# A change to a kernel

A Trainium2 kernel in raw Bass. Each change is traced through the code before it is run; then its result is given, and at the end why.

## The inputs

From the reference program:

~~~python
D_MODEL = 2048
BATCH = 1
SEQ = 512
DEPTH = 1
D_MIX = D_MODEL
NSA_HEADS = 8
NSA_KV_HEADS = 2
NSA_GROUP = NSA_HEADS // NSA_KV_HEADS
NSA_HEAD_DIM = 128
NSA_WIDTH = NSA_HEADS * NSA_HEAD_DIM
NSA_KV_WIDTH = NSA_KV_HEADS * NSA_HEAD_DIM
CMP_BLOCK = 32
CMP_STRIDE = 16
SLC_BLOCK = 64
SLC_TOP_N = 16
WINDOW = 512
SLC_QBLK = 64
WIN_QBLK = 128
RWKV_WIDTH = D_MIX - NSA_WIDTH
RWKV_HEAD_DIM = 64
RWKV_HEADS = RWKV_WIDTH // RWKV_HEAD_DIM
DECAY_LORA = 64
AAA_LORA = 64
SHIFT_COLS = 3 * RWKV_WIDTH + DECAY_LORA + AAA_LORA
NUM_BUCKETS = 32
MAX_DISTANCE = 1024
NORM_EPS = 1e-6
RWKV_GN_EPS = 64e-5
COL_Q = NSA_WIDTH
COL_KV = 6 * NSA_KV_WIDTH
COL_GATE = 3 * NSA_HEADS
COL_ZA = NSA_WIDTH
COL_ZB = RWKV_WIDTH
IN_COLS = COL_Q + COL_KV + COL_GATE + COL_ZA + SHIFT_COLS + COL_ZB
DEPTH_2 = 2
CHUNK = 64
Q_BLOCK = 128
N_MIXERS = 2
EPS = 1e-6
A_HEADS = 16
A_NOPE = 128
A_ROPE = 64
A_QK = A_NOPE + A_ROPE
A_V = 128
A_Q_LORA = 512
A_KV_LORA = 512
A_WIDTH = A_HEADS * A_V
def setup_inputs(seed=0):
    out = dict(first_inputs(seed))
    for name, value in second_inputs(seed + 1).items():
        if name != "x":
            out[name + "_2"] = value
    return out
def setup_inputs(seed=0):
    import zlib
    import numpy as np
    out = dict(_drawn_inputs(seed))
    spreads = {}
    factors = {'cmp_pos_k': 8.0,
     'rwkv_ln_b': 3.672,
     'a_norm_2': 8.0,
     'a_q_norm_2': 8.0,
     'a_kv_norm_2': 8.0,
     'a_q_gain_2': 8.0,
     'a_k_gain_2': 8.0,
     'b_norm_2': 4.89,
     'b_q_gain_2': 8.0,
     'b_k_gain_2': 8.0,
     'b_lambda_q2_2': 36.07,
     'b_lambda_k2_2': 9.693,
     'b_subln_2': 178.058,
     'b_lambda_q1_2': 2.824,
     'b_lambda_k1_2': 5.071}
    for name, (base, spread) in spreads.items():
        noise = np.random.default_rng([zlib.crc32(name.encode()), seed]).standard_normal(out[name].shape)
        drawn = base * np.exp(spread * noise) if base else spread * noise
        out[name] = __import__('jax').numpy.asarray(drawn.astype(out[name].dtype))
    for name, factor in factors.items():
        out[name] = (out[name] * factor).astype(out[name].dtype)
    return out
~~~

## The kernel

This version passes the check below. Parts that the changes do not touch are left out, as marked.

~~~python
from contextlib import ExitStack, contextmanager
import numpy as np
import concourse.bass as bass
from concourse import mybir
F32 = mybir.dt.float32
F32R = mybir.dt.float32r
I32 = mybir.dt.int32
ALU = mybir.AluOpType
ACT = mybir.ActivationFunctionType
AX = mybir.AxisListType.X
P = 128
T = 512
# ... lines 13 to 281 left out
def norm(k, n, gain, src=None, dst=0, add=False, ahead=None, prefetch=None):
# ... lines 283 to 289 left out
    with nc.Block() as block:
# ... lines 291 to 308 left out
        if ahead is not None:
            @block.sync
            def _(sp):
                for i in range(2):
                    j = (k.nt + i) % 2
                    sp.wait_ge(k.w_split, k.nt + i + 1)
                    for to, frm in ahead(k.WRAW[j], i):
# ... lines 316 to 462 left out
def layer1_tiles(st, w):
# ... lines 464 to 478 left out
    first = len(order)
# ... lines 480 to 484 left out
    return order, first
# ... lines 486 to 498 left out
def nsa(k, st, tiles, ntile, res_out):
# ... lines 500 to 531 left out
    h_mm, c_c, s_s, hb, o_mm, o_c = (k.sem("cmp_" + x) for x in ("hidden", "const", "sigmoid", "silu", "out", "copied"))
# ... lines 533 to 556 left out
    with nc.Block() as block:
# ... lines 558 to 725 left out
        def _(act):
# ... lines 727 to 732 left out
            def sigmoid(t):
                kind, c, _ = tiles[t]
                act.wait_ge(st.s_used, 2 * t + 2)
                bank = B[FBK[t % 2]]
                if kind == "gates":
                    A(TM[0:NGATE, :], bank[0:NGATE, :], ACT.Sigmoid).then_inc(a_sig, 1)
                    return
                h = c - ZA0
                if h >= 2:
                    act.wait_ge(s_out, h - 1)
                A(Z[:, h % 2, :], bank[:, :], ACT.Sigmoid).then_inc(a_sig, 1)
# ... lines 744 to 767 left out
            for t in range(SET):
# ... lines 769 to 774 left out
                if t == where[G0]:
                    sigmoid(t)
# ... lines 777 to 779 left out
            for n in range(NALL):
# ... lines 781 to 785 left out
                if t is not None and tiles[t][0] == "za":
                    sigmoid(t)
# ... lines 788 to 792 left out
        def _(dve):
            V = nc.vector
            TTn, STT, TS = V.tensor_tensor, V.scalar_tensor_tensor, V.tensor_scalar
            def evac(t):
                kind, c, _ = tiles[t]
                dve.wait_ge(st.s_used, 2 * t + 2)
                bank = B[FBK[t % 2]][:, :]
                if kind == "cmp":
                    out = KV[t // 2][:, t % 2, :]
                elif kind == "keys":
                    out = KK[:, (c - KS0) // 4, c % 2, :]
                elif kind == "values":
                    n = 2 * ((c - VS0) // 4) + c % 2
                    if n >= 2:
                        dve.wait_ge(v_t, n - 1)
                    out = EV[:, n % 2, :]
                elif kind == "query":
                    h = c - Q0
                    if h >= 2:
                        dve.wait_ge(s_mm, NI * (h - 1))
                    elif h == 0:
                        dve.wait_ge(h_mm, 2)
                    out = Q[:, h % 2, :]
                elif kind == "feature":
                    m = features.index(t)
                    if m >= 2:
                        dve.wait_ge(ev_out[m % 2], 16 * (m // 2))
                    else:
                        dve.wait_ge(v_t, 4)
                    out = EV[:, m % 2, :]
                else:
                    dve.wait_ge(a_sig, sigmoids.index(t) + 1)
                    if kind == "gates":
                        V.tensor_copy(TM[0:NGATE, :], TM[0:NGATE, :]).then_inc(evac_d, 1)
                    else:
                        z = Z[:, (c - ZA0) % 2, :]
                        TTn(z, bank, z, ALU.mult).then_inc(evac_d, 1)
                    return
                V.tensor_copy(out, bank).then_inc(evac_d, 1)
# ... lines 832 to 906 left out
            for t in range(SET):
                for u in (2 * t, 2 * t + 1):
                    st.split_low(dve, u + 3)
                evac(t)
# ... lines 911 to 915 left out
            for n in range(NALL):
# ... lines 917 to 922 left out
                if t is not None:
                    evac(t)
# ... lines 925 to 934 left out
        self.n = {e: len(names) for e, names in order.items()}
        self.next = dict.fromkeys(order, 0)
    def wait(self, eng, i, *steps):
        for s in steps if i >= 0 else ():
            e, name = s.split(".")
            eng.wait_ge(self.sem[e], i * self.n[e] + self.order[e][name])
    def did(self, instruction, e, name):
        assert self.order[e][name] == self.next[e] % self.n[e] + 1, (e, name, self.next[e] % self.n[e])
        self.next[e] += 1
        instruction.then_inc(self.sem[e], 1)
def rwkv(k, st, tiles, first, OU):
    nc, d = k.nc, k.d
    room = Room(k, 8 * T)
    take = room.take
    def chunks(n):
        return take(n * T).rearrange("p (n c f) -> p n c f", n=n, f=CH)
    AR = take(2 * T).rearrange("p (j t) -> p j t", t=T)
    TOK = chunks(5)
    BON2 = [take(T) for _ in range(2)]
    WC2 = [take(NCH) for _ in range(2)]
    TW = take(T)
    W2 = take(P)
    GTI, HB, ST = (take(T).rearrange("p (c f) -> p c f", f=CH) for _ in range(3))
    flat = take(3 * (T + 1))
    IN = flat.rearrange("p (n t) -> p n t", t=T + 1)
    M = take(3 * T).rearrange("p (n t) -> p n t", t=T)
    LW, AS, KK, SQN, L = (take(T) for _ in range(5))
    DT, RB = L, SQN
    EW, EWI, EWP = (flat[:, n * T:(n + 1) * T] for n in range(3))
    X = take(T).rearrange("p (c f) -> p c f", f=CH)
    SQ = take(T)
    VB = SQ
    Z = take(T)
    GB = take(4 * T).rearrange("p (c j f) -> p c j f", j=4, f=CH)
    TT = take(2 * T).rearrange("p (h j c f) -> p h j c f", h=2, j=2, f=CH)
    P1TA = take(2 * T).rearrange("p (c j f) -> p c j f", j=2, f=CH)
    LOT = [x.rearrange("p (c f) -> p c f", f=CH) for x in (take(T), take(T))]
    RQ = take(4 * 2 * TB).rearrange("p (n b e) -> p n b e", n=4, e=2)
    OMK = take(NPAIR)
    QT, Y = take(T), take(T)
    EV = room.tiles(2)
    NL = len(LEVELS)
    C, B = k.c, k.PSB
    DECAY = -float(np.exp(-0.5))
    HC = NCH // 2
    heads, halves, levels = range(2), range(2), range(1, NL)
    A_, B_, K_, V_ = 1, 2, 3, 4
    N = Marks(k, "rwkvp",
              pe=["zw", "za", "ss", "rk", "tV", "tB", "tK", "tA", "bs"],
              act=["sgw", "sga", "sqk", "root", "rb", "ew", "ewi", "ewp", "am", "tokV", "tokB", "tokK", "tokA"],
              dve=["z0", "dr", "mr", "dk", "mk", "dv", "mv", "nmax", "nrec", "scan", "lp", "kn", "ba", "bt", "kp", "kt", "at", "rt", "bo", "wc", "bon"])
    G = Marks(k, "rwkvg", pe=["g0", "g1", "g2", "g3", "lm"], dve=["gb0", "gb1", "gb2", "gb3", "t0a", "tt0a", "t0b"])
    S = Marks(k, "rwkvs",
              pool=[f"lot{l}" for l in levels],
              pe=[f"{x}{h}{l}" for l in levels[:-1] for x in "xt" for h in halves] + ["uv"] + [f"{x}{h}{NL - 1}" for x in "xt" for h in halves] + ["pt0", "pt1", "gt0", "h0", "gt1", "h1", "q", "y"] + [f"s{c}" for c in range(1, NCH - 1)] + ["yf"],
              act=[f"xc{h}{l}" for l in levels for h in halves] + ["uvc", "ptc0", "ptc1"],
              dve=[f"ta{h}{l}" for l in levels for h in halves] + ["gti", "hb", "qt"] + [f"su{c}" for c in range(1, NCH - 1)])
    E = Marks(k, "rwkvy", pe=["cen", "var", "vt"], act=["yy", "sqy", "yc", "vsqrt", "vb", "xh"], dve=["ve", "vrec", "yn", "yb", "yz", "xl"])
    w_in, w_m, w_t, col_zero = k.sem("rwkv_lora_in"), k.sem("rwkv_lora_mixed"), k.sem("rwkv_lora_tanh"), k.sem("rwkv_col_zero")
    ld, z_in = k.sem("rwkv_in"), k.sem("rwkv_z_in")
    s_store = [k.sem(f"rwkv_stored{j}") for j in range(2)]
# ... lines 996 to 1003 stand in the diff
    assert first + PRE + sum(NT) == len(tiles)
    where = {c: t for t, (_, c, _) in enumerate(tiles)}
    sigmoids = [t for t in range(first, len(tiles)) if tiles[t][0] == "zb"]
    def unit(i, j):
        return 2 * (first + PRE + sum(NT[:i])) + j if j < 2 * NT[i] else None
    def tile(i, j):
        return first + PRE + sum(NT[:i]) + j if j < NT[i] else None
    def stored(eng, t):
        m = t - first
        eng.wait_ge(s_store[m % 2], 16 * (m // 2) + 16)
    def blk(b):
        return slice(b * P, (b + 1) * P)
    def rows(e):
        return slice(64 * e, 64 * e + 64)
    def tok(c):
        return slice(c * CH, (c + 1) * CH)
    def lev(n, c=NCH):
        return C("lev", n * CH, (n + 1) * CH).unsqueeze(1).broadcast_to([P, c, CH])
    def eye(c):
        return C("eye").unsqueeze(1).broadcast_to([P, c, CH])
    with nc.Block() as block:
        @block.sync
        def _(sp):
            sp.dma_start(IN[:, 0, 1:T + 1], k.PROJ[WA0, :, :]).then_inc(w_in, 16)
            sp.wait_ge(w_m, 2)
            def load(i):
                N.wait(sp, i - 1, "pe.bs", "dve.wc")
                for c0 in (R0, K0, V0):
                    if where[c0 + i] >= first:
                        stored(sp, where[c0 + i])
                for n, c0 in enumerate((R0, K0, V0)):
                    sp.dma_start(IN[:, n, 1:T + 1], k.PROJ[c0 + i, :, :]).then_inc(ld, 16)
                for e, w in ((0, "rwkv_w2"), (1, "rwkv_a2")):
                    sp.dma_start(W2[rows(e), :], d[w][0, :, i * P:(i + 1) * P]).then_inc(ld, 16)
            def gate(i):
                E.wait(sp, i - 1, "dve.xl")
                if 1 <= i <= NPAIR - KEPT:
                    sp.wait_ge(o_spill, 32 * i)
                stored(sp, where[ZB0 + i])
                sp.dma_start(Z, k.PROJ[ZB0 + i, :, :]).then_inc(z_in, 16)
            def store(t):
                sp.wait_ge(evac_d, t - first + 1)
                m = (t - first) % 2
                sp.dma_start(k.PROJ[tiles[t][1], :, :], EV[:, m, :]).then_inc(s_store[m], 16)
            def spill(i):
                E.wait(sp, i, "dve.xl")
                for x, buf in enumerate((SQ, Z)):
                    sp.dma_start(k.MIXD[x][NPAIR + i, :, :], buf).then_inc(o_spill, 16)
            load(0)
            for u in range(2 * first, 2 * (first + PRE)):
                st.load(sp, u + 4)
                if u % 2 == 0 and u > 2 * first:
                    store(u // 2 - 1)
            store(first + PRE - 1)
            for i in range(NPAIR):
                if i + 1 < NPAIR:
                    load(i + 1)
                for j in range(4):
                    if unit(i, j) is not None:
                        st.load(sp, unit(i, j) + 4)
                    if j == 0 and i and tile(i - 1, 1) is not None:
# ... lines 1065 to 1083 left out
            for m in range(2):
                sp.wait_ge(s_store[m], 16 * ((len(tiles) - first + 1 - m) // 2))
# ... lines 1086 to 1096 left out
        def _(pe):
# ... lines 1098 to 1109 left out
            def piece(i, j):
# ... lines 1111 to 1114 left out
                if u % 2 == 0 and j % 2 == 0 and t > first:
                    pe.wait_ge(evac_d, t - first)
                st.matmuls(pe, u, B[FBK], k.XHT, k.XLT, 8 * (u % 2), u % 2 == 0, u % 2 == 1, j % 2)
            def out_half(n, part):
                i = NPAIR - 1
                if part == 0:
                    if n == 0:
                        pe.wait_ge(xa_back, 32)
                        pe.wait_ge(evac_d, len(tiles) - first)
# ... lines 1124 to 1126 left out
            def ahead(j):
                u = 2 * first + j
                if j % 2 == 0 and j:
                    pe.wait_ge(evac_d, j // 2)
                st.matmuls(pe, u, B[FBK], k.XHT, k.XLT, 8 * (u % 2), u % 2 == 0, u % 2 == 1)
# ... lines 1132 to 1207 left out
            def increments(i):
                for h in halves:
                    S.wait(pe, i, f"act.ptc{h}")
                    if h == 0:
                        S.wait(pe, i, f"dve.ta1{NL - 1}")
                    cs = range(HC * h, HC * h + HC)
                    S.did(each(cs, lambda c, e: mm(B[2][rows(e), tok(c)], P1TA[rows(e), c, 1, :], TOK[rows(e), B_, c, :], start=True, stop=True)), "pe", f"gt{h}")
                    def one(c, e, n):
                        if n:
                            return mm(B[3][rows(e), tok(c)], TOK[rows(e), B_, c, :], P1TA[rows(e), c, 0, :], start=False, stop=True)
                        return mm(B[3][rows(e), tok(c)], TOK[rows(e), K_, c, :], TOK[rows(e), V_, c, :], start=True, stop=False)
                    S.did(both(cs, one), "pe", f"h{h}")
            def outputs(i):
                S.did(each(range(NCH), lambda c, e: mm(B[0][rows(e), tok(c)], P1TA[rows(e), c, 1, :], GB[rows(e), c, 1, :], start=True, stop=True)), "pe", "q")
                E.wait(pe, i - 1, "dve.ve")
                def one(c, e, n):
                    if n:
                        return mm(B[5][rows(e), tok(c)], TOK[rows(e), V_, c, :], GB[rows(e), c, 3, :], start=False, stop=False)
                    return mm(B[5][rows(e), tok(c)], P1TA[rows(e), c, 0, :], GB[rows(e), c, 1, :], start=(c == 0), stop=False)
                S.did(both(range(NCH), one), "pe", "y")
            def state(i, c):
                S.wait(pe, i, "dve.hb" if c == 1 else f"dve.su{c - 1}")
                prev = HB[:, 0, :] if c == 1 else ST[:, c, :]
                S.did(each((c,), lambda c, e: mm(B[1][rows(e), 0:CH], GTI[rows(e), c, :], prev[rows(e), :], start=True, stop=True)), "pe", f"s{c}")
            def from_state(i):
                S.wait(pe, i, "dve.qt", f"dve.su{NCH - 2}")
                def one(c, e):
                    st = HB[rows(e), 0, :] if c == 1 else ST[rows(e), c, :]
                    return mm(B[5][rows(e), tok(c)], st, QT[rows(e), tok(c)], start=False, stop=(c == NCH - 1))
                S.did(each(range(1, NCH), one), "pe", "yf")
            def centred(i):
                E.wait(pe, i, "act.yy")
                if i + 1 < NPAIR:
                    N.wait(pe, i + 1, "dve.bon")
                else:
                    S.wait(pe, i, "act.uvc")
                E.did(mm(B[7][:, :], C("cen"), Y, start=True, stop=True), "pe", "cen")
            def variances(i):
                E.wait(pe, i, "act.sqy")
                for b in range(TB):
                    last = mm(B[5][:, 2 * b:2 * b + 2], SQ[:, blk(b)], C("cmask"), start=True, stop=True)
                E.did(last, "pe", "var")
            def out_roots(i):
                E.wait(pe, i, "act.vb")
                if i + 2 < NPAIR:
                    N.wait(pe, i + 2, "dve.nmax")
                E.wait(pe, i - 1, "dve.yn")
                for b in range(TB):
                    last = nc.tensor.transpose(B[6][:, blk(b)], VB[:, blk(b)], C("ident"))
                E.did(last, "pe", "vt")
            ahead(1)
            decays(0, 0)
            ahead(2)
            decays(0, 1)
            key_sums(0)
            ahead(3)
            key_roots(0)
            ahead(4)
            values_turned(0)
            bs_turned(0)
            ks_turned(0)
# ... lines 1269 to 1279 stand in the diff
                piece(i, 1)
                for l in levels:
                    products(i, l)
                    if l > 1:
                        piece(i, l)
                    if not more and l in (2, 4):
                        out_half(0, l // 2 - 1)
                    sums(i, l)
                    if l == 4:
                        value_scores(i)
                    if l == 1 and tail:
                        centred(i - 1)
                    if l in (2, 3) and more:
                        decays(i + 1, l - 2)
                    if l == 3 and tail:
                        variances(i - 1)
                    if l == 4 and more:
                        key_sums(i + 1)
                solved(i)
                piece(i, 6)
                increments(i)
                outputs(i)
                state(i, 1)
                if tail:
                    out_roots(i - 1)
                if more:
                    key_roots(i + 1)
                state(i, 2)
                if more:
                    values_turned(i + 1)
                state(i, 3)
                state(i, 4)
                if more:
                    bs_turned(i + 1)
                state(i, 5)
                state(i, 6)
                piece(i, 7)
                if more:
                    ks_turned(i + 1)
                    as_turned(i + 1)
                from_state(i)
                if more:
                    bonus_sums(i + 1)
                    for g in range(4):
                        gram(i + 1, g)
                    lower(i + 1)
            out_half(1, 0)
            centred(NPAIR - 1)
            out_half(1, 1)
            variances(NPAIR - 1)
            out_half(2, 0)
            out_roots(NPAIR - 1)
            out_half(2, 1)
            for part in range(2):
                out_half(3, part)
        @block.scalar
        def _(act):
            A = nc.scalar.activation
            act.wait_ge(w_m, 2)
            A(TW[0:64, :], TW[0:64, :], ACT.Tanh).then_inc(w_t, 1)
            def gates(i, e):
# ... lines 1341 to 1351 left out
            def sigmoid(t):
                if t is None or tiles[t][0] != "zb":
                    return
                m = t - first
                act.wait_ge(st.s_used, 2 * t + 2)
                if m >= 2:
                    act.wait_ge(s_store[m % 2], 16 * (m // 2))
                A(EV[:, m % 2, :], B[FBK][:, :], ACT.Sigmoid).then_inc(a_sig, 1)
# ... lines 1360 to 1363 left out
                N.did(A(SQN, M[:, 1, :], ACT.Square, scale=k.prm("k_k", i)), "act", "sqk")
            def root(i):
                N.wait(act, i, "dve.nmax")
                N.did(A(RQ[:, 1, :, :], RQ[:, 0, :, :], ACT.Sqrt), "act", "root")
            def wide(ap):
                return ap.unsqueeze(3).broadcast_to([P, TB, 2, CH])
            def spread(i):
                N.wait(act, i, "dve.nrec", "pe.ss")
                N.did(A(RB.rearrange("p (b e f) -> p b e f", b=TB, e=2), wide(RQ[:, 0, :, :]), ACT.Copy), "act", "rb")
            def exps(i):
                N.wait(act, i, "dve.lp")
                N.did(A(EW, L, ACT.Exp, scale=DECAY), "act", "ew")
                N.did(A(EWI, L, ACT.Exp, scale=-DECAY), "act", "ewi")
                N.did(A(EWP, EWP, ACT.Exp, scale=DECAY), "act", "ewp")
                N.wait(act, i, "act.ewi", "act.sga")
                N.did(A(L, AS, ACT.Identity, scale=k.prm("k_a", i), bias=OMK[:, i:i + 1]), "act", "am")
            def token_major(i, n, x):
                N.wait(act, i, "pe.t" + x)
                S.wait(act, i - 1, "pe.y")
                N.did(A(TOK[:, n, :, :], B[6 if x in "AB" else 7][:, :].rearrange("p (c f) -> p c f", f=CH), ACT.Copy), "act", "tok" + x)
            def out_copy(i):
                S.wait(act, i, "pe.yf")
                E.wait(act, i - 1, "act.xh", "dve.xl")
                E.did(A(Y, B[5][:, :], ACT.Copy), "act", "yy")
            def out_squares(i):
                E.wait(act, i, "pe.cen")
                E.wait(act, i - 1, "pe.vt")
                if 1 <= i <= NPAIR - KEPT:
                    act.wait_ge(o_spill, 32 * i)
                E.did(A(SQ, B[7][:, :], ACT.Square), "act", "sqy")
                E.did(A(Y, B[7][:, :], ACT.Copy), "act", "yc")
            def out_root(i):
                E.wait(act, i, "dve.ve")
                E.did(A(RQ[:, 3, :, :], RQ[:, 2, :, :], ACT.Sqrt), "act", "vsqrt")
            def out_spread(i):
                E.wait(act, i, "dve.vrec", "pe.var")
                E.did(A(VB.rearrange("p (b e f) -> p b e f", b=TB, e=2), wide(RQ[:, 2, :, :]), ACT.Copy), "act", "vb")
            def high(i):
                E.wait(act, i, "dve.yz")
                if i < NPAIR - KEPT:
                    E.wait(act, i, "pe.vt")
                    x = r32(SQ)
                else:
                    act.wait_ge(st.s_used, NU)
                    x = k.XH[:, i + NPAIR, :]
                E.did(A(x, Y, ACT.Copy), "act", "xh")
            def ahead(j):
                st.split_high(act, 2 * first + j + 3)
            ahead(0)
            gates(0, 0)
            ahead(1)
            gates(0, 1)
            squares(0)
            ahead(2)
            root(0)
            spread(0)
            ahead(3)
            exps(0)
            token_major(0, V_, "V")
            ahead(4)
            token_major(0, B_, "B")
# ... lines 1425 to 1433 stand in the diff
                    out_copy(i - 1)
                for l in levels:
                    for h in halves:
                        S.wait(act, i, f"pe.x{h}{l}")
                        if l == 1:
                            S.wait(act, i - 1, f"pe.t{h}{NL - 1}")
                        S.did(A(X[:, HC * h:HC * h + HC, :], B[h][:, 0:HC * CH].rearrange("p (c f) -> p c f", f=CH), ACT.Copy), "act", f"xc{h}{l}")
                    if l in (1, 2, 4):
                        split(i, l // 2)
                    if l == 2 and not more:
                        st.split_high(act, W0 + 3)
                    if l == 2 and tail:
                        out_squares(i - 1)
                    if l in (3, 4) and more:
                        gates(i + 1, l - 3)
                    if l == 3:
                        sigmoid(tile(i, 0))
                    if l == 4 and more:
                        squares(i + 1)
                S.wait(act, i, "pe.uv")
                S.wait(act, i - 1, "pe.pt1")
                S.did(A(TOK[:, 0, :, :], B[7][:, :].rearrange("p (c f) -> p c f", f=CH), ACT.Copy), "act", "uvc")
                if tail:
                    out_root(i - 1)
                if more:
                    root(i + 1)
                for h in halves:
                    S.wait(act, i, f"pe.pt{h}")
                    S.wait(act, i - 1, "pe.y")
                    S.did(A(P1TA[:, HC * h:HC * h + HC, :, :], B[h][:, :].rearrange("p (c j f) -> p c j f", j=2, f=CH), ACT.Copy), "act", f"ptc{h}")
                split(i, 3)
                if tail:
                    out_spread(i - 1)
                if more:
                    spread(i + 1)
                    exps(i + 1)
                    token_major(i + 1, V_, "V")
                if tail:
                    high(i - 1)
                if more:
                    token_major(i + 1, B_, "B")
                    token_major(i + 1, K_, "K")
                    token_major(i + 1, A_, "A")
                sigmoid(tile(i, 1))
            i = NPAIR - 1
            out_copy(i)
            out_squares(i)
            out_root(i)
            out_spread(i)
            st.split_high(act, W0 + 4)
            high(i)
            st.split_high(act, W0 + 5)
        @block.vector
        def _(dve):
            V = nc.vector
            TTn, STT, TS = V.tensor_tensor, V.scalar_tensor_tensor, V.tensor_scalar
            V.memset(IN[:, 0, 0:1], 0.0).then_inc(col_zero, 1)
            dve.wait_ge(w_in, 16)
            dve.wait_ge(col_zero, 1)
            TTn(M[:, 0, :], IN[:, 0, 0:T], IN[:, 0, 1:T + 1], ALU.subtract).then_inc(w_m, 1)
            dve.wait_ge(w_m, 1)
# ... lines 1495 to 1598 left out
                E.did(TS(RQ[:, 2, :, :], B[5][:, 0:2 * TB].rearrange("p (b e) -> p b e", e=2), 1.0 / 64, GN_EPS, ALU.mult, ALU.add), "dve", "ve")
            def out_recip(i):
                E.wait(dve, i, "act.vsqrt")
                E.did(V.reciprocal(RQ[:, 2, :, :], RQ[:, 3, :, :]), "dve", "vrec")
            def out_normed(i):
                E.wait(dve, i, "pe.vt")
                E.did(STT(out=Y, in0=Y, scalar=k.prm("ln_w", i), in1=B[6][:, :], op0=ALU.mult, op1=ALU.mult), "dve", "yn")
            def out_bonus(i):
                E.wait(dve, i, "dve.yn")
                E.did(STT(out=Y, in0=Y, scalar=k.prm("ln_b", i), in1=BON2[i % 2], op0=ALU.add, op1=ALU.add), "dve", "yb")
            def out_gated(i):
                E.wait(dve, i, "dve.yb")
                dve.wait_ge(z_in, i * 16 + 16)
                E.did(TTn(Y, Y, Z, ALU.mult), "dve", "yz")
            def low(i):
                E.wait(dve, i, "act.xh")
                hi, lo = (SQ, r32(Z)) if i < NPAIR - KEPT else (f32(k.XH[:, i + NPAIR, :]), k.XL[:, i + NPAIR, :])
                E.did(TTn(lo, Y, hi, ALU.subtract), "dve", "xl")
            def split(i, j):
                if unit(i, j) is not None:
                    st.split_low(dve, unit(i, j) + 3)
            def evac(t):
                if t is None:
                    return
                m = t - first
                dve.wait_ge(st.s_used, 2 * t + 2)
                ev, bank = EV[:, m % 2, :], B[FBK][:, :]
                if tiles[t][0] == "zb":
                    dve.wait_ge(a_sig, sigmoids.index(t) + 1)
                    TTn(ev, bank, ev, ALU.mult).then_inc(evac_d, 1)
                else:
                    if m >= 2:
                        dve.wait_ge(s_store[m % 2], 16 * (m // 2))
                    V.tensor_copy(ev, bank).then_inc(evac_d, 1)
            def ahead(j):
                st.split_low(dve, 2 * first + j + 3)
            ahead(0)
            zero(0)
            mixed(0, 0)
            mixed(0, 1)
            ahead(1)
            mixed(0, 2)
            evac(first)
            ahead(2)
            key_means(0)
            key_recip(0)
            ahead(3)
            scan(0)
            evac(first + 1)
            unit_keys(0)
            rates(0)
            scaled_keys(0)
            ahead(4)
            decayed_keys(0)
            removals(0)
            ahead(5)
            queries(0)
            bonus(0)
            evac(first + 2)
            put_bonus(0)
            gram(0)
# ... lines 1660 to 1665 stand in the diff
                    level(i, 0, l)
                    if more and l == 2:
                        zero(i + 1)
                    if more and l == 5:
                        key_means(i + 1)
                    level(i, 1, l)
                    if l in (1, 2, 4):
                        split(i, l // 2)
                    if l == 2 and not more:
                        st.split_low(dve, W0 + 3)
                    if more and l in (2, 3, 4):
                        mixed(i + 1, l - 2)
                    if l == 3:
                        evac(tile(i, 0))
                    if tail and l == 4:
                        out_means(i - 1)
                if tail:
                    out_recip(i - 1)
                if more:
                    key_recip(i + 1)
                    scan(i + 1)
                state_inputs(i)
                split(i, 3)
                state(i, 1)
                if tail:
                    out_normed(i - 1)
                state(i, 2)
                if more:
                    unit_keys(i + 1)
                if tail:
                    out_bonus(i - 1)
                state(i, 3)
                if more:
                    rates(i + 1)
                state(i, 4)
                if tail:
                    out_gated(i - 1)
                if more:
                    scaled_keys(i + 1)
                state(i, 5)
                if more:
                    decayed_keys(i + 1)
                    removals(i + 1)
                state(i, 6)
                if more:
                    queries(i + 1)
                    bonus(i + 1)
                if tail:
                    low(i - 1)
                evac(tile(i, 1))
                if more:
                    put_bonus(i + 1)
                    gram(i + 1)
            i = NPAIR - 1
            out_means(i)
            out_recip(i)
            st.split_low(dve, W0 + 4)
            out_normed(i)
            out_bonus(i)
            out_gated(i)
            low(i)
# ... lines 1727 to 1790 left out
def mixed_out(k, st, OU, angles):
# ... lines 1792 to 1797 left out
    def ahead(n):
        a = OU[n - 1, 1] + 4 if n else W0 + 6
        return range(a, OU[n, 1] + 4)
    with nc.Block() as block:
# ... lines 1802 to 1816 left out
        def _(act):
            for n in range(KT):
                for u in ahead(n):
# ... lines 1820 to 1836 left out
        def _(dve):
            for n in range(KT):
                for u in ahead(n):
# ... lines 1840 to 1887 left out
def latent(k, st, units, res_out):
# ... lines 1889 to 1943 left out
    a_evac, a_sig, a_sq, a_sum, a_mean, a_root, a_rec, a_norm, a_hi, a_lo = (k.sem("lat_" + x) for x in (
        "evacuated", "sigmoid", "squares", "summed", "mean", "root", "recip", "normed", "hi", "lo"))
# ... lines 1946 to 1966 left out
    with nc.Block() as block:
# ... lines 1968 to 2234 left out
        def _(act):
# ... lines 2236 to 2288 left out
            def sigmoid(t):
                g = t - KPE_TILE - 1
                act.wait_ge(a_evac, t + 1)
                if g >= 2:
                    act.wait_ge(a_gate, g - 1)
                A(SG[g % 2], GT[:, g % 2, :], ACT.Sigmoid).then_inc(a_sig, 1)
# ... lines 2295 to 2324 left out
            for t in range(2, AT):
# ... lines 2326 to 2332 left out
                elif t > KPE_TILE:
                    sigmoid(t)
# ... lines 2335 to 2392 left out
        def _(dve):
# ... lines 2394 to 2486 left out
            def evac(t):
                g = t - KPE_TILE - 1
                st.used(dve, AU[t, 1])
                if g >= 2:
                    dve.wait_ge(ev_out[g % 2], 16 * (g // 2))
                out = RAW[:, t, :] if g < -1 else KPR if g < 0 else GT[:, g % 2, :]
                TTn(out, bank_of(t)[:, :], RSA, ALU.mult).then_inc(a_evac, 1)
# ... lines 2494 to 2567 left out
            for t in range(2, AT):
                for h in halves:
                    st.split_low(dve, AU[t, h] + 3)
                if t == 2:
                    evac(0)
                    evac(1)
                if t > KPE_TILE + 1:
                    gated(t - 1)
                evac(t)
# ... lines 2577 to 2645 left out
def layer3(k, st, units, carry):
# ... lines 2647 to 2690 left out
    v_bias, v_max, v_nmax, v_rec, v_pa, v_prob, v_evac, v_rqr, v_rqx, v_dg, v_key, v_osr, v_o, v_oz, v_lo, v_lam, v_gate, v_rs = (s("d_dve_" + x) for x in (
        "biased", "max", "scaled_max", "recips", "first", "probs", "evacuated", "q_recip", "q_factor", "diag", "keys", "out_recip", "out", "out_gated", "out_low", "lambda", "gated", "norm"))
    a_kroot, a_exp, a_pt, a_sq, a_root, a_rs, a_sig, a_os, a_oroot, a_hi, a_lam, a_oc = (s("d_act_" + x) for x in (
        "key_roots", "exps", "pt", "squares", "roots", "norm", "sigmoid", "out_squares", "out_root", "out_high", "lambda", "out_copied"))
# ... lines 2695 to 2710 left out
    with nc.Block() as block:
# ... lines 2712 to 2915 left out
        def _(act):
# ... lines 2917 to 2948 left out
            def sigmoid(p, j):
                act.wait_ge(v_evac, evacs(p, 6 + j))
                if p:
                    act.wait_ge(v_gate, 2 * p + j - 1)
                Ac(SG[:, j, :], Z[p % 2][:, j, :], ACT.Sigmoid).then_inc(a_sig, 1)
# ... lines 2954 to 2981 left out
            for p in range(BH):
                a, b, m = p - 1, p - 2, U0 + 16 * p + 3
                st.split_high(act, m)
                if p:
                    sigmoid(p - 1, 1)
# ... lines 2987 to 3028 left out
                sigmoid(p, 0)
# ... lines 3030 to 3033 left out
            sigmoid(a, 1)
# ... lines 3035 to 3063 left out
        def _(dve):
# ... lines 3065 to 3076 left out
            def distances():
                npos = [0]
                def do(ins):
                    npos[0] += 1
                    ins.then_inc(pos_s, 1)
                    dve.wait_ge(pos_s, npos[0])
                dve.wait_ge(pos_in, 32)
                do(V.tensor_copy(PF, PI))
                do(V.tensor_copy(PQF, PQI))
                do(TS(CI, PI, 6, None, ALU.arith_shift_right))
                do(TS(CQI, PQI, 6, None, ALU.arith_shift_right))
                do(V.tensor_copy(CF, CI))
                do(V.tensor_copy(CQF, CQI))
                for tb in range(TB):
                    do(TS(DM[:, tb, :], PF, PQF[:, tb:tb + 1], None, ALU.subtract))
                    do(TS(ANG, DM[:, tb, :], -1.0, None, ALU.mult))
                    do(TTn(DM[:, tb, :], DM[:, tb, :], ANG, ALU.max))
                    do(TS(ANG, CF, CQF[:, tb:tb + 1], BIG, ALU.is_gt, ALU.mult))
                    do(TTn(DM[:, tb, :], DM[:, tb, :], ANG, ALU.add))
# ... lines 3096 to 3103 left out
            def evac(p, i):
                c = i % 2
                if i in (4, 5):
                    dve.wait_ge(p_v, 2 * p + c + 1)
                    if p >= 2:
                        dve.wait_ge(p_values, 2 * (p - 1))
                    for j in HALF:
                        b = 2 * c + j
                        last = TS(VT[p % 2][:, b, :], FB[c][:, 2 * P * j:2 * P * j + 2 * P], RC[:, b:b + 1], None, ALU.mult)
                    last.then_inc(v_evac, 1)
                    return
                st.used(dve, U0 + 2 * (8 * p + i) + 1)
                if i < 4:
                    if p >= 2:
                        dve.wait_ge(p_scores, NS * (p - 1))
                    out = (QN, KN)[i // 2][p % 2][:, c, :]
                else:
                    out = Z[p % 2][:, c, :]
                TTn(out, FB[c][:, :], RB, ALU.mult).then_inc(v_evac, 1)
# ... lines 3123 to 3137 left out
                    dve.wait_ge(v_bias, 2 * g + c + 1)
                    V.tensor_reduce(MX[:, j + c:j + c + 1], S_[:, g % 3, c, :], AX, ALU.max, negate=True).then_inc(v_max, 1)
                dve.wait_ge(v_max, 2 * g + 2)
                TS(MX[:, 6 + j:8 + j], MX[:, j:j + 2], slope(a), None, ALU.mult).then_inc(v_nmax, 1)
            def difference(a, u):
                g = nth(a, u)
                j = 2 * (g % 3)
                dve.wait_ge(a_exp, 2 * g + 2)
                V.reciprocal(MX[:, 18 + j:20 + j], MX[:, 12 + j:14 + j]).then_inc(v_rec, 1)
                dve.wait_ge(v_rec, 2 * g + 1)
                TTn(MX[:, 24 + j:25 + j], MX[:, 19 + j:20 + j], LM[:, 5:6], ALU.mult).then_inc(v_rec, 1)
                x = S_[:, g % 3, 0, :]
                TS(x, x, MX[:, 18 + j:19 + j], None, ALU.mult).then_inc(v_pa, 1)
                dve.wait_ge(v_rec, 2 * g + 2)
                dve.wait_ge(v_pa, g + 1)
                STT(out=x, in0=S_[:, g % 3, 1, :], scalar=MX[:, 24 + j:25 + j], in1=x, op0=ALU.mult, op1=ALU.add).then_inc(v_prob, 1)
            def factors(p):
                dve.wait_ge(a_root, p + 1)
                V.reciprocal(RQM[:, 0:NS], RQM[:, 0:NS]).then_inc(v_rqr, 1)
                dve.wait_ge(v_rqr, p + 1)
                TS(RQ[p % 2], RQM[:, 0:NS], HD ** -0.5 / slope(p), None, ALU.mult).then_inc(v_rqx, 1)
            def key_recip(p, c):
                dve.wait_ge(a_kroot, 2 * p + c + 1)
                V.reciprocal(SQ[:, c, :], SQ[:, c, :]).then_inc(v_dg, 1)
            def keys(p):
                for c in HALF:
                    dve.wait_ge(v_dg, 2 * p + c + 1)
                    x = KN[p % 2][:, c, :]
                    STT(out=x, in0=x, scalar=LM[:, 7:8], in1=SQ[:, c, :], op0=ALU.mult, op1=ALU.mult).then_inc(v_key, 1)
            def output(b):
                dve.wait_ge(a_oroot, b + 1)
                V.reciprocal(RS, RS).then_inc(v_osr, 1)
                dve.wait_ge(v_osr, b + 1)
                dve.wait_ge(v_gate, 2 * b + 2)
                for j in HALF:
                    STT(out=TM[:, j, :], in0=ob(b)[j][:, :], scalar=k.prm("subln", j), in1=RS, op0=ALU.mult, op1=ALU.mult).then_inc(v_o, 1)
                for j in HALF:
                    dve.wait_ge(v_o, 2 * b + j + 1)
                    STT(out=TM[:, j, :], in0=TM[:, j, :], scalar=1.0 - LAM_INIT, in1=Z[b % 2][:, j, :], op0=ALU.mult, op1=ALU.mult).then_inc(v_oz, 1)
            def low(b):
                for j in HALF:
                    dve.wait_ge(a_hi, 2 * b + j + 1)
                    if b >= BH - 2:
                        TTn(XL[2 * b + j], TM[:, j, :], f32(XH[2 * b + j]), ALU.subtract).then_inc(v_lo, 1)
                    else:
                        TTn(r32(HL[:, 2 + j, :]), TM[:, j, :], HL[:, j, :], ALU.subtract).then_inc(v_lo, 1)
            def out_evac(n):
                st.used(dve, OU[n, 1])
                dve.wait_ge(rt_in[n % 4], 16 * (n // 4) + 16)
                if n >= 2:
                    dve.wait_ge(p_ot, n - 1)
                TTn(OT[n % 2], OUB[n % NFIRST][:, :], RT[n % 4], ALU.add).then_inc(v_evac, 1)
            row_norm()
            for p in range(BH):
                a, b, m = p - 1, p - 2, U0 + 16 * p + 3
                st.split_low(dve, m)
                if p:
                    evac(p - 1, 7)
                    gate(p - 1, 0)
                if a >= 0:
                    bias(a, 0)
# ... lines 3199 to 3206 stand in the diff
                    lam()
                st.split_low(dve, m + 3)
                st.split_low(dve, m + 4)
                evac(p, 1)
                if a >= 0:
                    bias(a, 1)
                    difference(a, 1)
                st.split_low(dve, m + 5)
                st.split_low(dve, m + 6)
                evac(p, 2)
# ... lines 3217 to 3222 stand in the diff
                st.split_low(dve, m + 9)
                if b >= 0:
                    output(b)
                st.split_low(dve, m + 10)
                if b >= 0:
                    low(b)
                st.split_low(dve, m + 11)
                evac(p, 4)
                evac(p, 5)
                st.split_low(dve, m + 12)
                if a >= 0:
                    bias(a, 3)
                factors(p)
                if a >= 0:
                    difference(a, 3)
                st.split_low(dve, m + 13)
                key_recip(p, 0)
                st.split_low(dve, m + 14)
                evac(p, 6)
                key_recip(p, 1)
                keys(p)
                st.split_low(dve, m + 15)
            a, b = BH - 1, BH - 2
            evac(a, 7)
            gate(a, 0)
            bias(a, 0)
            difference(a, 0)
            gate(a, 1)
            bias(a, 1)
            difference(a, 1)
            bias(a, 2)
            bias(a, 3)
            difference(a, 2)
            difference(a, 3)
            m = U0 + NPU
            st.split_low(dve, m + 3)
            output(b)
            low(b)
            for u in (4, 5):
                st.split_low(dve, m + u)
            output(a)
            st.split_low(dve, m + 6)
            low(a)
            for u in (7, 8):
                st.split_low(dve, m + u)
            for n in range(KT):
                if n >= NFIRST:
                    st.split_low(dve, m + 2 * n + 4)
                out_evac(n)
                st.split_low(dve, m + (NFIRST + 4 + n if n < NFIRST else 2 * n + 5))
def build(nc, dram, stop=None):
    with ExitStack() as ctx:
        k = Kernel(nc, ctx, dram)
        setup(k)
        with k.weights():
            layers(k, dram, stop)
def layers(k, dram, stop):
    st = Stream(k, "w")
    tiles, first = layer1_tiles(st, dram["w_in"][0, :, :])
    mixed_units = first_out_units(st, dram["w_out"][0, :, :])
    units = latent_units(st, dram["a_w_in_2"][0, :, :], dram["a_w_q_up_2"][0, :, :], dram["a_w_kv_up_2"][0, :, :], dram["a_w_out_2"][0, :, :])
    last = diff_units(st, dram["b_w_in_2"][0, :, :], dram["b_w_out_2"][0, :, :])
    with k.scope():
        res_out = k.sem("l1_res_out")
        norm(k, KT, "pre_g", prefetch=(st, res_out))
        with k.scope():
            nsa(k, st, tiles, first, res_out)
        with k.scope():
            rwkv(k, st, tiles, first, mixed_units)
# ... lines 3292 to 3303 left out
def kernel(**inputs):
# ... lines 3305 to 3310 left out
    dram = {n: nc.dram_tensor(n, a.shape, mybir.dt.from_np(a.dtype), kind="ExternalInput").ap() for n, a in arrays.items()}
    dram["out"] = nc.dram_tensor("out", (1, T, D), F32, kind="ExternalOutput").ap()
# ... lines 3313 to 3315 left out
~~~

## The check

Each version is built for the chip and then run in the instruction-level simulator with its race detector on. The run must end, and the outputs must be finite and agree with the reference within bounds. A version can fail by a data race, a semaphore race, a deadlock, NaN or inf, wrong values, a read of memory that it has not written, or a refusal by the build. The simulator fills memory that was never written with NaN and refuses most reads of bytes that still belong to an earlier tile.

## Change 1, to the kernel above

~~~diff
--- before.py
+++ after.py
@@ -996,8 +996,8 @@
     evac_d, a_sig, o_spill, x_back, xa_back = (k.sem("rwkv_" + x) for x in ("evacuated", "sigmoid", "spilled", "x_back", "xa_back"))
     FBK = 4
     KEPT = 3
-    NT = [2, 2, 2, 2, 2, 2, 1, 0]
-    PRE = 4
+    NT = [2, 2, 2, 2, 2, 1, 1, 0]
+    PRE = 5
     NU = 2 * len(tiles)
     W0 = NU
     OUTB = out_banks(k)
@@ -1269,11 +1269,12 @@
             ahead(5)
             as_turned(0)
             bonus_sums(0)
+            ahead(6)
             for g in range(4):
                 gram(0, g)
             lower(0)
-            ahead(6)
-            ahead(7)
+            for j in range(7, 2 * PRE):
+                ahead(j)
             for i in range(NPAIR):
                 more, tail = i + 1 < NPAIR, i > 0
                 piece(i, 0)
@@ -1425,9 +1426,10 @@
             ahead(5)
             token_major(0, K_, "K")
             token_major(0, A_, "A")
-            ahead(6)
-            ahead(7)
-            sigmoid(first + 3)
+            for j in range(6, 2 * PRE):
+                ahead(j)
+            for t in range(first + 3, first + PRE):
+                sigmoid(t)
             for i in range(NPAIR):
                 more, tail = i + 1 < NPAIR, i > 0
                 if tail:
@@ -1660,6 +1662,10 @@
             ahead(6)
             ahead(7)
             evac(first + 3)
+            for t in range(first + 4, first + PRE):
+                ahead(2 * (t - first))
+                ahead(2 * (t - first) + 1)
+                evac(t)
             for i in range(NPAIR):
                 more, tail = i + 1 < NPAIR, i > 0
                 for l in levels:
@@ -3199,8 +3205,6 @@
                     difference(a, 0)
                     gate(p - 1, 1)
                 st.split_low(dve, m + 1)
-                if p == 0:
-                    distances()
                 st.split_low(dve, m + 2)
                 evac(p, 0)
                 if p == 0:
@@ -3217,6 +3221,8 @@
                 st.split_low(dve, m + 7)
                 st.split_low(dve, m + 8)
                 evac(p, 3)
+                if p == 0:
+                    distances()
                 if a >= 0:
                     bias(a, 2)
                     difference(a, 2)
~~~

### Trace

1. The hunks in order.
- Constants: `NT` goes from [2,2,2,2,2,2,1,0] to [2,2,2,2,2,1,1,0] and `PRE` from 4 to 5. This touches `unit`, `tile`, the SP loops, bank 4 (`FBK`), `EV`, `evac_d`, `a_sig` and `s_store`.
- PE: `ahead(6)` moves before the gram products; `ahead(7)` to `ahead(9)` follow `lower(0)`.
- ACT: `ahead(6)` to `ahead(9)`, then `sigmoid` of `first + 3` and `first + 4`.
- DVE: after `evac(first + 3)` come `ahead(8)`, `ahead(9)`, `evac(first + 4)`.
- Layer 3, DVE: `distances()` moves from after `split_low(m + 1)` to after `evac(p, 3)`, for p = 0. It touches `DM`, `ANG`, `PF`, `CF`, `pos_s`, `pos_in`.

2. Tile count. Old: 4 + 13 = 17. New: 5 + 12 = 17. `assert first + PRE + sum(NT) == len(tiles)` therefore holds. Writing f for `first`, the old pairs took tiles f+4,5 / 6,7 / 8,9 / 10,11 / 12,13 / 14,15 / 16. The new pairs take f+5,6 / 7,8 / 9,10 / 11,12 / 13,14 / 15 / 16. Every tile comes at the same pair or earlier.

3. SP. The loop now covers u = 2f to 2f+9 and loads units 2f+4 to 2f+13. Stores f, f+1, f+2, f+3 are issued at u = 2f+2, 2f+4, 2f+6, 2f+8, then `store(first + PRE - 1)` issues f+4. Pair 0 starts at unit 2f+10 and loads 2f+14, so no unit is skipped. At u = 2f+8 the load of 2f+12 stands before the store of f+3; that store does not hold it back.
The final wait still counts 17 stores: 9 on parity 0 and 8 on parity 1. In pair 6 `tile(5, 1)` is None and guarded. Could `load(i + 1)` or `gate(i)` need a store not yet issued? Tiles only move earlier, so that worry closes for the printed calls. Lines 1065 to 1083 are left out.

4. PE. `ahead(6)` waits for `evac_d` >= 3, met by `evac(first + 2)`. On DVE that stands before `put_bonus(0)` and `gram(0)`, so it needs nothing from the PE's later grams. Its neighbours write other work; `FBK` is bank 4, and the old code also ran `ahead(5)` just before `as_turned`. `ahead(7)` has odd j and no evacuation wait. `ahead(8)` waits for `evac_d` >= 4, which means `evac(first + 3)`. `ahead(9)` follows it.
Pair 0 then waits at tile f+5 for `evac_d` >= 5, the new `evac(first + 4)`. The counts agree.

5. `EV` reuse. Tile f+3 has m = 3 and uses slot 1; it waits for `s_store[1]` >= 16, the store of f+1. Tile f+4 has m = 4 and uses slot 0; it waits for `s_store[0]` >= 32, the stores of f and f+2. Both are issued earlier on SP. The DMA completion increment is 16 and at most one store per parity is in flight. This closes the overwrite question.

6. Which of these tiles needs a sigmoid? The nsa phase has feature tiles. The mixer has 8 pairs, so R, K, V give 24 tiles, WA gives 1 and zb gives 8, 33 in all; 17 remain here. ACT's printed prologue calls no `sigmoid` for f, f+1, f+2, while DVE evacuates all three. A zb tile among them would wait on `a_sig` without an increment. The first explicit call was `sigmoid(first + 3)`, which does something only if f+3 is zb. This matches three R/K/V tiles followed by a gate. The order itself is in omitted lines 464 to 484, so this is an inference, though a strong one.

7. The DVE order. `evac(first + 3)`, if zb, executes `dve.wait_ge(a_sig, sigmoids.index(t) + 1)`, here `a_sig` >= 1. That increment comes only from ACT's `sigmoid(first + 3)`. In the old ACT stream it stood behind `ahead(7)`. It now stands behind `ahead(8)` and `ahead(9)`.
Those are `split_high(act, 2f + 11)` and `split_high(act, 2f + 12)`. Can ACT finish both without that sigmoid?

8. The depth of the split ring. `Stream` is in omitted lines, so the depth must be inferred from the lead. Every phase splits u+3 while unit u is worked and loads u+4. That fits four split slots: splitting u+3 replaces unit u-1.
The DVE prologue agrees: `evac(first)` stands before `ahead(3)` (split 2f+6, replacing 2f+2, whose matmul needs `evac_d` >= 1). `evac(first + 1)` stands before `ahead(5)` (2f+8, replacing 2f+4, needing 2). `evac(first + 2)` stands before `ahead(7)` (2f+10, replacing 2f+6, needing 3). The new DVE lines also keep `evac(first + 3)` before `ahead(9)` (2f+12, replacing 2f+8, needing 4).
At the end, W0+3 is split inside the last pair and W0+4 only after the loop, again one unit behind use.

9. Run ACT with four slots. `ahead(6)` replaces 2f+5: free. `ahead(7)` replaces 2f+6: needs `evac_d` 3, and no sigmoid. `ahead(8)` replaces 2f+7, which is also free after PE's `ahead(7)`. `ahead(9)` replaces 2f+8 and must wait until PE has used unit 2f+8.
PE's `ahead(8)` waits for `evac_d` >= 4. DVE's `evac(first + 3)` waits for `a_sig` >= 1. ACT issues that only after `ahead(9)`. The cycle closes: ACT waits for PE, PE for DVE, DVE for ACT. The ScalarE queue is strict FIFO by the Trainium skill's PSUM page, so the sigmoid cannot pass the blocked split. With three slots the block comes one unit earlier; with five or more it would not arise.

10. Does the steady loop share the cycle? In pair i, `split(i, 0)` and `split(i, 1)` come first, then at l == 3 `sigmoid(tile(i, 0))`, then `split(i, 2)` and `split(i, 3)`. The last replaces the pair's unit 2, whose matmul needs the first tile's evacuation; the sigmoid stands before it. The loop is safe, and only the new prologue order breaks the rule.

11. `distances()`. It still runs once, at p = 0, with each step followed by its own `pos_s` wait. Its first consumer, `bias(a, 0)`, runs at p = 1, later on the same engine with the waits inside `do`. Whether `PF`, `PI` or `ANG` share bytes with `QN`, `KN` or a buffer another engine fills in the gap stands in omitted lines. This lies in a later phase than the cycle.

12. Weighing. Counts, stores, `EV` slots and pair order close. The earliest fault is the wait cycle in the rwkv prologue: `ahead(9)` on ACT before `sigmoid(first + 3)`. Under the inferred four-deep ring and zb tile it holds on every schedule. The layer 3 move is only a possible fault and comes later. The forecast is a deadlock, with the remaining doubt on the unseen ring depth and tile order.

Verdict before the run: it deadlocks (chance of passing: 23 in 100).

### Result

The version deadlocked.

~~~text
DeadlockException: Deadlock detected!
simulate(): machine quiescent with 12 timeline(s) still parked — deadlock:
  Core 0: DVE waits for ACT, ACT waits for PE, PE waits for DVE.
  Core 0: DVE is stuck at I-13355 (TensorTensor, kernel.py:1630): rwkv_sigmoid (Sem157) is 0 and must be >= 1. ACT I-12546 (Activation, kernel.py:1360) would add 1, but comes 3 instructions after I-12543, where ACT is stuck; 7 more instructions would add to it.
  Core 0: ACT is stuck at I-12543 (Activation, kernel.py:406): w_w_used (Sem134) is 98 and must be >= 99. PE I-7126 (Matmult, kernel.py:423) would add 1, but comes 24 instructions after I-7102, where PE is stuck; 291 more instructions would add to it.
  Core 0: PE is stuck at I-7102 (EventSemaphore, just before kernel.py:421): rwkv_evacuated (Sem156) is 3 and must be >= 4. DVE I-13355 (TensorTensor, kernel.py:1630) would a
~~~

## Trying a fix

Step 9 found this cycle: ACT is stuck with `w_w_used` at 98 of 99, PE with `rwkv_evacuated` at 3 of 4, DVE with `rwkv_sigmoid` at 0 of 1. `sigmoid(first + 3)` must precede `ahead(8)` and `ahead(9)` on ACT, the order that DVE already has.

~~~diff
--- before.py
+++ after.py
@@ -1427,7 +1427,7 @@
             token_major(0, K_, "K")
             token_major(0, A_, "A")
-            for j in range(6, 2 * PRE):
-                ahead(j)
             for t in range(first + 3, first + PRE):
+                ahead(2 * (t - first))
+                ahead(2 * (t - first) + 1)
                 sigmoid(t)
             for i in range(NPAIR):
~~~

ACT now runs `ahead(6)`, `ahead(7)`, `sigmoid(first + 3)`, `ahead(8)`, `ahead(9)`, `sigmoid(first + 4)`. The first sigmoid needs only units through 2f+7, so DVE can evacuate and PE can pass its wait for 4. Counts of `a_sig`, `evac_d` and splits stay the same. The remaining risk is what the deadlock hid: the moved `distances()` may share buffers in omitted lines with work before its new place. Passing is more likely than not. Chance of passing: 73 in 100.

The patched version passed the check.

The run confirms that the new order on ACT ends the deadlock; the patched version was not run on a chip. The patch cures the fault and keeps `PRE`, `NT` and the moved `distances()`, which no run tested alone. "must precede `ahead(8)`" is too strict if the ring has four slots: there only `ahead(9)` has to wait. "needs only units through 2f+7" leaves out the wait for `s_store[1]` >= 16.

## Why change 1 failed

The rule: on an in-order queue, an increment must not stand behind a wait that depends on it. It follows from ScalarE's strict FIFO. The kernel before the change issued no split beyond `ahead(7)` before the sigmoid; `split(0, 0)` and `split(0, 1)` came after it. A chip would hang too: the waits are real semaphore waits and every queue involved is blocked.

The trace in hindsight. Steps 7 to 9 decided it, with the ring depth in steps 8 and 9 inferred. Step 8 inferred the four-slot ring from the lead, because `Stream` is left out. The values 98 and 99 fit it; alone they fit three slots as well, with ACT stuck in `ahead(8)`, but the message puts the sigmoid only 3 instructions after the stuck split, so that split is `ahead(9)`. The DVE prologue fits three too: `evac(first)`, `evac(first + 1)` and `evac(first + 2)` stand before `ahead(2)`, `ahead(4)` and `ahead(6)`. The cycle closes at either depth. Step 6 inferred that tile `first + 3` is a zb tile; the missing sigmoid, with 7 more increments behind it, confirms this against 8 zb tiles. Step 11 left open the byte sharing around `distances()`. The patched version keeps that move, `NT` and `PRE`, so in the simulator they are accepted together; on a chip, not run.

To carry over. When a software-pipelined prologue is lengthened, write out each engine's order per tile, and check that no wait stands, on its own queue, before an increment that it needs directly or through other engines. Here the wait was a split's for a slot's release, and the increment was that of the sigmoid which the evacuation behind that release needs.
